# A change to a kernel

A Trainium2 kernel in Tile. Each change is traced through the code before it is run; then its result is given, and at the end why.

## The inputs

From the reference program:

~~~python
D_MODEL = 1024
BATCH = 1
SEQ = 128
DEPTH = 2
DEC_BATCH = 1
DEC_SEQ = 512
PAST_LEN = 128
GRID_W = 64
N_MIXERS = 2
N_FOURIER_LAYERS = (DEPTH + 1) // 2
N_NA_LAYERS = DEPTH // 2
N_HEADS = 16
HEAD_DIM = D_MODEL // N_HEADS
N_FOURIER_GROUPS = 8
FOURIER_GROUP_DIM = D_MODEL // N_FOURIER_GROUPS
WIN_ROWS_MAX = 8
WIN_COLS = 16
D_FF = 2816
N_MOD = 9
RMS_EPS = 1e-6
kernel_name = "hybrid_fnet_natten_macaron_step"
_drawn_inputs = setup_inputs
def setup_inputs(seed: int = 0) -> dict:
    key = jax.random.key(seed)
    ks = jax.random.split(key, 18)
    f32 = jnp.float32
    def nrm(k, shape, scale):
        return jax.random.normal(k, shape, f32) * scale
    return {
        "x_prompt": nrm(ks[0], (BATCH, SEQ, D_MODEL), 1.0),
        "x_sample": nrm(ks[1], (DEC_BATCH, DEC_SEQ, D_MODEL), 1.0),
        "cache_k": nrm(ks[2], (DEC_BATCH, N_NA_LAYERS, N_HEADS, PAST_LEN, HEAD_DIM), 1.0),
        "cache_v": nrm(ks[3], (DEC_BATCH, N_NA_LAYERS, N_HEADS, PAST_LEN, HEAD_DIM), 1.0),
        "c": nrm(ks[4], (DEC_BATCH, D_MODEL), 1.0),
        "c_ctx": nrm(ks[5], (D_MODEL,), 1.0),
        "w_mod": nrm(ks[6], (DEPTH, D_MODEL, N_MOD * D_MODEL), 0.5 * D_MODEL ** -0.5),
        "b_mod": nrm(ks[7], (DEPTH, N_MOD * D_MODEL), 0.01),
        "norm_pre": 1.0 + nrm(ks[8], (DEPTH, 3, D_MODEL), 0.02),
        "norm_post": 1.0 + nrm(ks[9], (DEPTH, 3, D_MODEL), 0.02),
        "ffn_w1": nrm(ks[10], (DEPTH, 2, D_MODEL, 2 * D_FF), D_MODEL ** -0.5),
        "ffn_w2": nrm(ks[11], (DEPTH, 2, D_FF, D_MODEL), D_FF ** -0.5),
        "four_w_in": nrm(ks[12], (N_FOURIER_LAYERS, D_MODEL, D_MODEL), D_MODEL ** -0.5),
        "four_w_out": nrm(ks[13], (N_FOURIER_LAYERS, D_MODEL, D_MODEL), D_MODEL ** -0.5),
        "na_w_qkv": nrm(ks[14], (N_NA_LAYERS, D_MODEL, 3 * D_MODEL), D_MODEL ** -0.5),
        "na_w_out": nrm(ks[15], (N_NA_LAYERS, D_MODEL, D_MODEL), D_MODEL ** -0.5),
        "na_rpb": nrm(ks[16], (N_NA_LAYERS, N_HEADS, 2 * WIN_ROWS_MAX - 1, 2 * WIN_COLS - 1), 0.02),
    }
def setup_inputs(seed=0):
    import zlib
    import numpy as np
    out = dict(_drawn_inputs(seed))
    spreads = {}
    factors = {'b_mod': 2.987, 'norm_post': 5.421, 'na_rpb': 8.0}
    for name, (base, spread) in spreads.items():
        noise = np.random.default_rng([zlib.crc32(name.encode()), seed]).standard_normal(out[name].shape)
        drawn = base * np.exp(spread * noise) if base else spread * noise
        out[name] = __import__('jax').numpy.asarray(drawn.astype(out[name].dtype))
    for name, factor in factors.items():
        out[name] = (out[name] * factor).astype(out[name].dtype)
    return out
~~~

## The kernel

This version passes the check below. Parts that the changes do not touch are left out, as marked.

~~~python
from contextlib import ExitStack
from functools import partial
import numpy as np
import concourse.bacc as bacc
import concourse.bass as bass
import concourse.tile as tile
from concourse import mybir
from concourse.bass_utils import run_bass_kernel_spmd
from concourse.masks import make_identity
F32 = mybir.dt.float32
F32R = mybir.dt.float32r
AF = mybir.ActivationFunctionType
ALU = mybir.AluOpType
PSUM = bass.MemoryType.PSUM
P = 128
D = 1024
NCH = D // P
LAT = 512
CTX = 128
TOK = LAT + CTX
HALF = TOK // 2
DEPTH = 2
DFF = 2816
NF = DFF // P
HEADS = 16
HD = 64
QUADS = 4
GRID_W = 64
ROWS = 8
WIN = 16
GROUP = 128
EPS = 1e-6
MASKED = -1e30
UNIT = 1024
NWU = 6
NRAW = 4
NBLK = 20
SLICES = ((0, 4), (4, 8), (8, 12), (12, 16), (16, 22))
FAST = range(4, NF)
LATE = (NF - 2, NF - 1)
BEHIND = (36, 12, 28, 32, 12, 8)
BANKS = {"main": 4, "score": 2, "turn": 1, "sum": 1}
TEMPS = {"square": (2, TOK), "total": (2, TOK), "rms": (2, 3 * P), "left": (4, 384), "right": (3, 384)}
SEGS = (
# ... lines 45 to 47 left out
SPAN = ((0, HALF), (HALF, TOK))
BOTH = ((0, 0), (1, 0), (0, 1), (1, 1))
BM = 896
KL = 640
QUERY_SEGS = (((0, HALF, 64),), ((HALF, 448, HALF + 64), (448, LAT, 0)))
KEY_SEGS = (((0, P, P), (P, HALF, 3 * P)), ((HALF, 384, HALF + 256), (384, LAT, 0)))
BLOCK_KEYS = (slice(0, 3), slice(3, 0, -1), slice(2, 5), slice(0, 5, 2))
BLOCK_BIAS = (slice(0, 5, 2), slice(3, 6), slice(4, 7), slice(3, 6))
TAKEN = (
# ... lines 57 to 61 left out
QKV_ORDER = [("q", 0), ("k", 0), ("q", 1), ("k", 1), ("v0", 1), ("v1", 1), ("v0", 0), ("v1", 0), ("v0", 1), ("v1", 1)]
# ... lines 63 to 66 left out
QKV = list(dict.fromkeys(QKV_ORDER))
def queries(pair, p0):
    return pair[0][:, p0 * LAT : (p0 + 1) * LAT]
class Hidden:
    def __init__(self, block, quads):
        self.new, self.quads, self.blocks = block, quads, {}
    def block(self, part, c, half):
        key = (part, c // 4, half) if self.quads else (part, c // 2)
        if key not in self.blocks:
            self.blocks[key] = self.new(F32R).rearrange("p (c t) -> p c t", c=4 if self.quads else 2)
        return self.blocks[key]
    def at(self, part, c, half, n=1):
        b = self.block(part, c, half)
        if self.quads:
            return b[:, c % 4 : c % 4 + n, :]
        lo, hi = SPAN[half]
        return b[:, c % 2 : c % 2 + n, lo:hi]
    def chunk(self, c, half):
        return self.at(0, c, half)[:, 0, :], self.at(1, c, half)[:, 0, :]
    def tokens(self, part, c, a, b):
        return self.block(part, c, 0)[:, c % 2, a:b]
class Kernel:
    def __init__(self, ctx, tc, io, subs=6):
        self.tc, self.nc, self.io, self.subs = tc, tc.nc, io, subs
        pool = lambda name, bufs, **k: ctx.enter_context(tc.tile_pool(name=name, bufs=bufs, **k))
        self.keep = pool("keep", 1)
        self.raw = pool("raw", NRAW)
        self.wts = pool("wts", NWU)
        self.blkp = pool("blk", NBLK)
        self.dram = pool("dram", 1, space=bass.MemoryType.DRAM)
        self.tmp = pool("tmp", 1)
        self.small = pool("small", 8)
        self.psum = pool("psum", 8, space=PSUM)
# ... lines 100 to 108 left out
        self.woven = []
        self.latest = None
        self.xs = {}
        self.hs = {n: Hidden(self.ring, n % 3 != 1) for n in range(DEPTH * 3)}
        self.fast, self.mixed = {}, []
    def name(self, what):
        self.serial += 1
        return f"{what}_{self.serial}"
    def bank(self, kind="main"):
        return self.psum.tile([P, 512], F32, tag=kind, name=self.name(kind), bufs=BANKS[kind])
    def temp(self, kind):
        n, width = TEMPS[kind]
        return self.tmp.tile([P, width], F32, tag=kind, name=self.name(kind), bufs=n)
    def ring(self, dt):
        return self.blkp.tile([P, 2 * TOK], dt, tag="blk", name=self.name("ring"))
    def col(self, n):
        return self.small.tile([P, n], F32, tag=f"col{n}", name=self.name("col"))
    def raw_tile(self, src, width=UNIT):
        t = self.raw.tile([P, UNIT], F32, tag="raw", name=self.name("raw"))[:, :width]
        self.nc.sync.dma_start(out=t, in_=src)
        return t
    def unit(self, i, ahead=3):
        while self.sent <= min(i + ahead, len(self.units) - 1):
            self.split_done[self.sent] = self.send(*self.units[self.sent])
            self.sent += 1
        return self.split_done[i]
    def send(self, kind, src):
        nc, two, one = self.nc, slice(512, UNIT), slice(0, 512)
        at = slice(0, UNIT)
# ... lines 138 to 140 left out
        elif kind == "sums":
            up, gate = self.raw_tile(src), self.fast["gate"]
            raw = self.raw.tile([P, UNIT], F32, tag="raw", name=self.name("sums"))
# ... lines 144 to 157 left out
        else:
            hi, lo = (self.wts.tile([P, UNIT], F32R, tag=tag, name=self.name(tag))[:, :n] for tag in ("hi", "lo"))
# ... lines 160 to 166 left out
    def mix(self):
        raw = self.mixed.pop(0)
        hi, lo = (self.ring(F32R)[:, :UNIT] for _ in range(2))
        self.split(hi, lo, raw)
        return hi, lo
    def behind(self, n=1):
        for _ in range(n):
            if self.background:
                self.background.pop(0)()
    def split(self, hi, lo, src):
        a = self.nc.scalar.activation(hi, src, AF.Copy)
        return a, self.nc.vector.tensor_tensor(lo, src, hi.bitcast(F32), op=ALU.subtract)
    def behind_of(self, *instructions):
        stack = ExitStack()
        for i in instructions:
            stack.enter_context(self.tc.issue_after(i.ins))
        return stack
    def mm3(self, out, whi, wlo, xhi, xlo, start, stop, more=False):
        mm = partial(self.nc.tensor.matmul, skip_group_check=True) if more else self.nc.tensor.matmul
        mm(out, whi, xhi, start=start, stop=False)
        mm(out, whi, xlo, start=False, stop=False)
        self.latest = mm(out, wlo, xhi, start=False, stop=stop)
        self.tick(3 * 0.46 * max(256, out.free_size()))
    def tick(self, ns):
        self.now += ns
        for half in (0, 1):
            while self.side[half] and self.side[half][0] <= self.now:
                self.step(half)
        while self.woven and self.due <= self.now:
            self.due += self.pace
            self.woven.pop(0)()
    def step(self, half):
        due, gen = self.side[half]
        wait = next(gen, None)
        self.side[half] = None if wait is None else (max(due, 0) + wait, gen)
    def launch(self, half, gen, wait):
        assert self.side[half] is None
        self.normed[half] = [False, False]
        self.side[half] = (self.now + wait, gen)
    def finish(self, half):
        while self.side[half]:
            self.step(half)
    def proj(self, w, at, half, ktiles=NCH, kind="main"):
        ps = self.bank(kind)
        for k in range(ktiles):
            a = at(k)
            self.mm3(ps[:, :HALF], w[0][:, a : a + P], w[1][:, a : a + P], *self.h.chunk(k, half), k == 0, k == ktiles - 1)
        return ps
    def multi(self, ws, half):
        pss = [self.bank() for _ in ws]
        for k in range(NCH):
            a = k * P
            for w, ps in zip(ws, pss):
                self.mm3(ps[:, :HALF], w[0][:, a : a + P], w[1][:, a : a + P], *self.h.chunk(k, half),
                         k == 0, k == NCH - 1)
        return pss
    def setup(self):
        nc, io, keep = self.nc, self.io, self.keep
        self.y = keep.tile([P, NCH, TOK], F32, name="y")
        self.wide = keep.tile([P, 2, D], F32, name="wide")
        self.vec = keep.tile([P, DEPTH * 120], F32, name="vec")
        self.sk = keep.tile([P, NCH, 2], F32, name="sk")
        self.mod = keep.tile([P, DEPTH, 2, 72], F32, name="mod")
        self.coef = keep.tile([P, DEPTH, 3, 3, 2, NCH], F32, name="coef")
        self.ones = keep.tile([P, P], F32, name="ones")
        self.ident = keep.tile([P, P], F32, name="ident")
        self.mean = keep.tile([P, 1], F32, name="mean")
        self.power = keep.tile([P, 3], F32, name="power")
        self.junk = keep.tile([P, D], mybir.dt.bfloat16, name="junk")
# ... lines 236 to 245 left out
    def begin(self):
# ... lines 247 to 251 left out
        next(chain)
        ps = self.bank("turn")
        sel = self.ident.rearrange("p (j r) -> p j r", j=4)[:, :, :2]
        for idx in (1, 0):
            out = ps[:, idx * 256 : (idx + 1) * 256]
            for k in range(NCH):
                raw = self.wts.tile([P, UNIT], F32, tag=("hi", "lo")[k % 2], name=self.name("first"))
                load = nc.sync.dma_start(out=raw, in_=io["w_mod_k"][idx, k])
                for j in range(4):
                    self.latest = nc.tensor.matmul(out[32 * j : 32 * j + 32], self.conds[:, k, :],
                                                   raw[:, j * 256 : (j + 1) * 256], start=k == 0, stop=k == NCH - 1)
                if idx == 1 and k in (3, 5, 7):
                    next(chain)
                if idx == 0 and k == 4:
                    self.unit(0, 0)
            with self.tc.high_priority():
                rows = self.temp("left")[:, :256]
                nc.scalar.activation(rows, out, AF.Copy)
                turned = self.bank("score")[:, :16]
                for a in range(2):
                    nc.tensor.matmul(turned[:, a * 8 : a * 8 + 8].rearrange("p (j c) -> p j c", j=4),
                                     rows[:, a * P : (a + 1) * P], sel, start=True, stop=True)
                for cond in range(2):
                    m = self.mod[:, 0, cond, idx * NCH : (idx + 1) * NCH].rearrange("p (j a) -> p j a", a=2)
                    nc.vector.tensor_copy(m, turned.rearrange("p (a j c) -> p c j a", a=2, j=4)[:, cond])
                    self.coefs(0, idx, (cond,))
            with self.tc.high_priority():
                next(chain, None)
        with self.tc.issue_after(load.ins), self.tc.issue_after(self.shifted.ins):
            self.unit(0, 3)
            for c in range(0, NCH, 2):
# ... lines 283 to 312 left out
    def new_x(self, n):
        self.xs[n] = [self.ring(F32).rearrange("p (c t) -> p c t", c=2) for _ in range(NCH // 2)]
    def xpair(self, n, c, half):
        lo, hi = SPAN[half]
        return self.xs[n][c // 2][:, :, lo:hi]
    def bias_of(self, layer, idx):
        a = layer * 120 + idx * NCH
        return self.vec[:, a : a + NCH]
    def gain_of(self, layer, sub, post):
        a = layer * 120 + 72 + (24 if post else 0) + sub * NCH
        return self.vec[:, a : a + NCH]
    def gemv(self, raw, layer, j, conds=(0, 1)):
        for cond in conds:
            last = self.nc.vector.scalar_tensor_tensor(
                out=self.junk, in0=raw, scalar=1.0, in1=self.wide[:, cond, :],
                op0=ALU.mult, op1=ALU.mult, accum_out=self.mod[:, layer, cond, j : j + 1])
        return last
# ... lines 330 to 345 left out
    def pair(self, tile, c, half, n=2):
        lo, hi = SPAN[half]
        return tile[:, c : c + n, lo:hi]
    def sum_square(self, acc, src):
        nc = self.nc
        if acc is None:
            acc = self.temp("total").rearrange("p (c t) -> p c t", c=2)
            nc.scalar.activation(acc, src, AF.Square)
            return acc
        sq = self.temp("square").rearrange("p (c t) -> p c t", c=2)
        self.squared = nc.scalar.activation(sq, src, AF.Square)
        nc.vector.tensor_tensor(acc, acc, sq, op=ALU.add)
        return acc
    def weigh(self, layer, sub, half, m, acc):
        final = half == 1 and layer * 3 + sub == self.subs - 1 and m >= NCH - 2
        if final:
            sq = self.temp("square")[:, :HALF]
# ... lines 363 to 376 left out
    def inverse_rms(self, acc, root=2200, fold=1800):
# ... lines 378 to 380 left out
        if not final:
            with high():
                nc.vector.tensor_tensor(acc[:, 0], acc[:, 0], acc[:, 1], op=ALU.add)
            acc = [acc[:, 0]]
            yield fold
        in_turn = lambda: self.tc.issue_after(self.latest.ins) if self.latest else ExitStack()
        ps = self.bank("sum")
        cuts = (0, P, HALF - P)
        with in_turn():
            for j, t in enumerate(cuts):
                nc.tensor.matmul(ps[:, j : j + 1], acc[0][:, t : t + P], self.mean, start=True, stop=True)
        col = self.col(3)
        with high():
            self.summed = nc.vector.tensor_scalar_add(col, ps[:, :3], EPS)
            nc.gpsimd.tensor_tensor(col, col, self.power, op=ALU.pow)
        yield root
        ps = self.bank("sum")
        with in_turn():
            for j, t in enumerate(cuts):
                self.spread = nc.tensor.matmul(ps[:, t : t + P], col[:, j : j + 1].to_broadcast([P, P]), self.ident,
                                               start=True, stop=True)
        r = self.temp("rms")[:, :HALF]
        with high():
            nc.scalar.activation(r, ps[:, :HALF], AF.Copy)
        if final:
# ... lines 406 to 408 left out
    def pre(self, layer, sub, half, acc=None, fold=1800):
# ... lines 410 to 419 left out
        for c in range(0, NCH, 2):
            with high() if c == 0 else ExitStack():
                t = self.pair(self.y, c, half)
                nc.vector.tensor_tensor(t, self.xpair(n, c, half), rb.to_broadcast([P, 2, HALF]), op=ALU.mult)
# ... lines 424 to 433 left out
    def post(self, layer, sub, half, acc, last):
        nc = self.nc
        lo, hi = SPAN[half]
        r = yield from self.inverse_rms(acc, 2800 if half and sub != 1 else 2200)
        final = type(r) is tuple
        r, rp = r if final else (r, r)
        acc = None
        for c in range(0, NCH, 2):
            with self.tc.high_priority() if c == NCH - 2 else ExitStack():
                t = self.pair(self.y, c, half)
                engine, rb = (nc.gpsimd, r) if final and c == 2 else (nc.vector, rp)
                engine.tensor_tensor(t, t, rb[:, :HALF].unsqueeze(1).to_broadcast([P, 2, HALF]), op=ALU.mult)
                x = self.xpair(layer * 3 + sub + 1, c, half)
                engine.tensor_tensor(x, x, t, op=ALU.add)
                if last:
                    queue = nc.scalar if final and c == 2 else nc.sync
                    queue.dma_start(out=self.io["x_out"][:, c : c + 2, lo:hi], in_=x)
                else:
# ... lines 452 to 456 left out
    def ffn(self, layer, which, base, boundary):
# ... lines 458 to 462 left out
        def hidden(f, v, half):
            lo, hi = SPAN[half]
            self.split(g[f][:, 0, lo:hi], g[f][:, 1, lo:hi], v[:, :HALF])
        def w1(fs, half):
# ... lines 467 to 470 left out
            if len(fs) == 1 or n == half == 0:
                for f in fs:
                    for j in range(2):
                        w = self.unit(base + self.w1_at[f] + j)
                        with self.tc.issue_after(self.latest.ins):
                            pss.append(self.proj(w, lambda k: k * P, half, kind="score" if f == 2 else "main"))
            else:
                pss = self.multi([self.unit(base + self.w1_at[f] + j) for f in fs for j in range(2)], half)
            for i, f in enumerate(fs):
                gate, up = pss[2 * i], pss[2 * i + 1]
                s, v = self.temp("left"), self.temp("right")
                with self.tc.high_priority():
                    nc.scalar.activation(s[:, :HALF], gate[:, :HALF], AF.Silu)
                    nc.vector.tensor_tensor(v[:, :HALF], up[:, :HALF], s[:, :HALF], op=ALU.mult)
# ... lines 485 to 487 left out
        def part(i, k):
            return sums[i][0][:, k, :], sums[i][1][:, k, :]
        def combine(step):
            if step == 0:
                if n:
                    self.spilled = [self.dram.tile([P, 2 * TOK], F32, tag=f"spill{c}", name=self.name("spill"))
# ... lines 494 to 512 left out
        def product(f, ps, unit, at, x, start):
            w = mixes[f] if unit is None else self.unit(base + self.w1_at[f] + unit)
            for k in range(4):
                a = at + k * P
                self.mm3(ps, w[0][:, a : a + P], w[1][:, a : a + P], *x(k), start and k == 0, k == 3, not start)
        def w1_fast(f):
            g[f] = self.ring(F32R).rearrange("p (a t) -> p a t", a=2)
            late = f in LATE
            a, q = (self.temp("left")[:, :HALF] for _ in range(2))
            s, v = (self.temp("right")[:, :HALF] for _ in range(2))
            x, y, z = (self.bank(kind)[:, :HALF] for kind in ("main", "score", "main"))
            product(f, x, 0, 0, lambda k: self.h.chunk(k, 0), True)
            with high():
                nc.scalar.activation(a, x, AF.Copy)
            product(f, y, 1, 512, lambda k: part(2, k), True)
            with high():
                tt(q, y, a, op=ALU.subtract)
            product(f, z, 1, 0, lambda k: part(3, k), True)
            with high():
                tt(a, q, z, op=ALU.subtract)
            if not late:
                w = one(f, a, 2)
            product(f, x, 0, 512, lambda k: self.h.chunk(4 + k, 0), False)
            with high():
                nc.scalar.activation(s, x, AF.Silu)
            product(f, z, 2, 0 if late else 512, lambda k: part(4, k), False)
            with high():
                tt(v, q, z, op=ALU.subtract)
                tt(v, v, s, op=ALU.mult)
# ... lines 542 to 546 left out
        def one(f, a, unit):
            w = self.bank()[:, :HALF]
            product(f, w, unit, 0, lambda k: part(1, k), True)
            with high():
                tt(a, a, w, op=ALU.add)
            return w
        def two(f, a, q, w, unit, at):
            product(f, w, unit, at, lambda k: self.h.chunk(4 + k, 1), False)
            with high():
                nc.vector.scalar_tensor_tensor(out=q, in0=w, scalar=-1.0, in1=q, op0=ALU.mult, op1=ALU.subtract)
                nc.scalar.activation(q, q, AF.Silu)
                tt(a, a, q, op=ALU.mult)
                hidden(f, a, 1)
        def tail(f):
            a, q = kept[f]
            two(f, a, q, one(f, a, None), None, 512)
        acc = [None, None]
        seeded = {}
        def seed(s, half, m):
            lo, hi = SPAN[half]
            ps = seeded[s, half, m] = self.bank()
            with self.tc.high_priority():
                nc.scalar.activation(ps[:, :HALF], self.y[:, m, lo:hi], AF.Copy)
        def w2_part(ps, s, half, m, fs):
            f0, f1 = SLICES[s]
            lo, hi = SPAN[half]
            for f in fs:
                u, a = self.w2_tile(s, m, f - f0)
                w = self.unit(base + u)
                self.mm3(ps[:, :HALF], w[0][:, a : a + P], w[1][:, a : a + P],
                         g[f][:, 0, lo:hi], g[f][:, 1, lo:hi], f == f0 and s == 0, f == f1 - 1, s > 0)
        def w2(s, half, m):
            f0, f1 = SLICES[s]
            lo, hi = SPAN[half]
            fs = range(f0, f1)
            if f1 == NF and half == m == 0:
                for i in range(2):
                    w2_part(seeded[s, half, i], s, half, i, fs[:-1])
            ps = seeded.pop((s, half, m), None) or self.bank()
            w2_part(ps, s, half, m, fs[-1:] if f1 == NF and half == 0 and m < 2 else fs)
            with self.tc.high_priority():
                nc.scalar.activation(self.y[:, m, lo:hi], ps[:, :HALF], AF.Copy)
            if f1 == NF:
                acc[half] = self.weigh(layer, 2 * which, half, m, acc[half])
        passed = done = 0
        adds = [(a[0], half, a[1]) for op, a, half in self.ffn_plan if op == "w2" and a[0]]
        for op, a, half in self.ffn_plan:
            if op == "w2" and a[0]:
                while adds and len(seeded) < 2 and adds[0][0] == a[0]:
                    seed(*adds.pop(0))
            if op == "w1":
# ... lines 598 to 623 left out
    def plan_ffn(self):
# ... lines 625 to 646 left out
        for op, v, half in plan:
# ... lines 648 to 651 left out
            elif op == "w1":
                for f in v:
                    if f not in self.w1_at:
                        self.w1_at[f] = len(self.ffn_units)
                        self.ffn_units += [("w1", f, 0), ("w1", f, 1)]
            elif op == "w2" and v[0] not in self.w2_at:
                self.w2_at[v[0]] = len(self.ffn_units)
                f0, f1 = SLICES[v[0]]
                self.ffn_units += [("w2", f0, j) for j in range(f1 - f0)]
    def w2_tile(self, s, m, i):
        t = m * (SLICES[s][1] - SLICES[s][0]) + i
        return self.w2_at[s] + t // 8, t % 8 * P
    def list_units(self):
# ... lines 665 to 667 left out
        for i in range(DEPTH):
            for sub in range(3):
# ... lines 670 to 683 left out
                else:
                    self.units += [("plain", io["qkv"][QKV.index(key)]) for key in QKV_ORDER]
                    self.square_units("na_out")
    def square_units(self, name):
        self.units += [("block" if m >= NWU else "plain", self.io[name][m]) for m in range(NCH)]
    def out_proj(self, layer, base, boundary, rest=None):
# ... lines 690 to 693 left out
        if rest:
            for k in range(NCH):
                if k == NCH - 1:
                    rest()
                for m, half in order[:4]:
                    if k == 0:
                        early[m, half] = self.bank()
                    w, a = self.unit(base + m), k * P
                    self.mm3(early[m, half][:, :HALF], w[0][:, a : a + P], w[1][:, a : a + P],
                             *self.h.chunk(k, half), k == 0, k == NCH - 1)
        for m, half in order:
# ... lines 705 to 708 left out
            acc[half] = self.weigh(layer, 1, half, m, acc[half])
            if layer == 0 and half == 0 and m < 6:
                self.behind()
            if m == NCH - 1:
                boundary(half, acc[half])
    def fourier(self, base, boundary):
# ... lines 715 to 737 left out
        def zero(g0):
            ps = self.bank("sum")
            nc.tensor.matmul(ps[:, :8], cos, self.y[:, g0 : g0 + 4, 0 : LAT + 1 : LAT], start=True, stop=True)
            c = self.col(8)
            v = ps[:, :8].rearrange("p (g t) -> p g t", t=2)
            cc = c.rearrange("p (g t) -> p g t", t=2)
            nc.scalar.activation(cc[:, :, 0], v[:, :, 0], AF.Copy, scale=LAT ** -0.5)
            nc.scalar.activation(cc[:, :, 1], v[:, :, 1], AF.Copy, scale=CTX ** -0.5)
            for i in range(4):
                first[g0 + i] = (c[:, 2 * i : 2 * i + 1], c[:, 2 * i + 1 : 2 * i + 2])
        for half in (0, 1):
            lo, hi = SPAN[half]
            self.finish(half)
            for m0 in (0, 4):
                pss = self.multi([self.unit(base + m) for m in range(m0, m0 + 4)], half)
                with self.tc.high_priority():
                    for m, ps in zip(range(m0, m0 + 4), pss):
                        nc.scalar.activation(self.y[:, m, lo:hi], ps[:, :HALF], AF.Copy)
# ... lines 756 to 760 left out
        def channels(g):
# ... lines 762 to 765 left out
            v = self.ring(F32R)
            ps = self.bank("score")
            for t in range(2):
                nc.tensor.matmul(ps[:, t * P : (t + 1) * P], u[:, 4 + t * P : 4 + (t + 1) * P], cos, start=True, stop=True)
                nc.tensor.matmul(ps[:, (2 + t) * P : (3 + t) * P], lat[:, t * P : (t + 1) * P], sin, start=True, stop=True)
            pc = self.bank("turn")
            nc.tensor.matmul(pc[:64, :P], u[:, LAT + 1 : LAT + 65], cos, start=True, stop=True)
            nc.tensor.matmul(pc[64:127, :P], more[:, :63], sin, start=True, stop=True)
# ... lines 774 to 778 left out
        def positions(g):
            v, x = vs.pop(g)
            hi, lo = v[:, :512], v[:, 512:1024]
            pa, pb = self.bank(), self.bank()
            for ps, w, n, at in ((pa, even_w, 258, 0), (pb, odd_w, 256, 256)):
                for t in range(2):
# ... lines 785 to 789 left out
            y, a = self.y[:, g, :], self.temp("left")
            nc.scalar.activation(a[:, :257], pa[:, :257], AF.Identity, bias=f)
            nc.scalar.activation(h.tokens(0, g, LAT, TOK), pa[:, 384:512], AF.Identity, bias=fc)
            nc.vector.tensor_tensor(y[:, 4:260], a[:, :256], pb[:, :256], op=ALU.add)
            nc.vector.tensor_tensor(y[:, 260:LAT][:, ::-1], a[:, 4:256], pb[:, 4:256], op=ALU.subtract)
            nc.vector.tensor_tensor(y[:, 1:4][:, ::-1], a[:, 1:4], pb[:, 1:4], op=ALU.subtract)
            nc.vector.tensor_copy(y[:, :1], a[:, 256:257])
            nc.vector.scalar_tensor_tensor(out=h.tokens(1, g, LAT, TOK), in0=pa[:, 384:512], scalar=fc,
                                           in1=h.tokens(0, g, LAT, TOK).bitcast(F32), op0=ALU.add, op1=ALU.subtract)
            self.split(h.tokens(0, g, 0, LAT), h.tokens(1, g, 0, LAT), y[:, :LAT])
        channels(0)
        for g in range(NCH):
            if g + 1 < NCH:
                channels(g + 1)
            positions(g)
        self.out_proj(0, base + NCH + 2, boundary)
    def weave(self, parts, ns):
        assert not self.woven
        self.woven = parts
        self.pace = ns / max(1, len(parts))
        self.due = self.now + self.pace
    def flush(self):
        while self.woven:
            self.woven.pop(0)()
    def attention(self, base, boundary):
        nc, io = self.nc, self.io
        self.cache = [self.ring(F32)[:, :D] for _ in range(2)]
        for i in range(2):
            nc.sync.dma_start(out=self.cache[i], in_=io["cache"][:, i])
        at = {key: base + n for n, key in enumerate(QKV_ORDER)}
        early = {key: base + QKV_ORDER.index(key) for key in QKV_ORDER}
        pairs, values, ctx_qk = {}, {}, {}
        def open_pair(c):
            pairs[c] = tuple(self.ring(F32R) for _ in range(3))
        sides = [(slice(64 * p0, 64 * p0 + 64), slice(64 - 64 * p0, 128 - 64 * p0)) for p0 in range(2)]
        def query(c, half, ps):
            qs = [queries(pairs[c], p0) for p0 in range(2)]
            base = SPAN[half][0]
            for lo, hi, to in QUERY_SEGS[half]:
                for p0, (rows, other) in enumerate(sides):
                    nc.scalar.activation(qs[p0][rows, to : to + hi - lo], ps[rows, lo - base : hi - base], AF.Copy,
                                         scale=HD ** -0.5)
            if half:
                ctx_qk[c] = self.temp("rms")
                for p0, (rows, other) in enumerate(sides):
                    q = ctx_qk[c][:, p0 * P : (p0 + 1) * P]
                    nc.gpsimd.memset(q[other], 0.0)
                    nc.scalar.activation(q[rows], ps[rows, LAT - HALF : HALF], AF.Copy, scale=HD ** -0.5)
            for lo, hi, to in QUERY_SEGS[half]:
                for p0, (rows, other) in enumerate(sides):
                    q = qs[p0][:, to : to + hi - lo]
                    nc.vector.scalar_tensor_tensor(out=q[other], in0=ps[rows, lo - base : hi - base], scalar=HD ** -0.5,
                                                   in1=q[rows].bitcast(F32), op0=ALU.mult, op1=ALU.subtract)
        def cached(c):
            for p0, (rows, other) in enumerate(sides):
                cache = self.cache[0][rows, c * P : (c + 1) * P]
                k = pairs[c][1 + p0][rows]
                nc.scalar.activation(k[:, 2 * P : 3 * P], cache, AF.Copy)
                nc.gpsimd.tensor_tensor(k[:, KL + 2 * P : KL + 3 * P], cache, k[:, 2 * P : 3 * P].bitcast(F32),
                                        op=ALU.subtract)
        def key(c, half, ps):
            ks = pairs[c][1:]
            base = SPAN[half][0]
            for lo, hi, to in KEY_SEGS[half]:
                for p0, (rows, other) in enumerate(sides):
                    nc.scalar.activation(ks[p0][rows, to : to + hi - lo], ps[rows, lo - base : hi - base], AF.Copy)
            for lo, hi, to in KEY_SEGS[half]:
                for p0, (rows, other) in enumerate(sides):
                    nc.vector.tensor_tensor(ks[p0][rows, KL + to : KL + to + hi - lo], ps[rows, lo - base : hi - base],
                                            ks[p0][rows, to : to + hi - lo].bitcast(F32), op=ALU.subtract)
            if half:
                kx = ctx_qk[c][:, 2 * P :]
                nc.vector.tensor_copy(kx, ps[:, LAT - HALF : HALF])
                nc.sync.dma_start(out=io["k_out"][c], in_=kx)
        def double(c):
            for p0, (rows, other) in enumerate(sides):
                k = pairs[c][1 + p0]
                nc.vector.tensor_copy(k[other], k[rows])
        def qk(c):
            open_pair(c)
            cached(c)
            for which, put in (("q", query), ("k", key)):
                for half in (0, 1):
                    ps = self.proj(self.unit(at[which, c]), lambda kk: kk * P, half)
                    with self.tc.high_priority():
                        put(c, half, ps)
            double(c)
        def v_out(quad, t, ps):
            for i, v in enumerate(values[quad]):
                nc.vector.tensor_copy(v[:, t, :], ps[:, i * P : (i + 1) * P])
                if t == 4:
                    nc.sync.dma_start(out=io["v_out"][2 * quad + i], in_=v[:, t, :])
        def v_tiles(quad, ts, at=at, bank="main"):
            if quad not in values:
                kind = ("total", "square")[quad % 2]
                values[quad] = [self.temp(kind).rearrange("p (t d) -> p t d", t=5) for _ in range(2)]
            w = [self.unit(at["v0", quad]), self.unit(at["v1", quad])]
            for t in ts:
                ps = self.bank(bank)
                for kk in range(NCH):
                    a = [self.h.tokens(part, kk, t * P, (t + 1) * P) for part in range(2)]
                    ww = w[kk // 4]
                    ws = slice((kk % 4) * 256, (kk % 4) * 256 + 256)
                    self.mm3(ps[:, :256], a[0], a[1], ww[0][:, ws], ww[1][:, ws], kk == 0, kk == NCH - 1)
                v_out(quad, t, ps)
        def products(jobs, half=None):
            todo = []
            for job in jobs:
                if job[0] == "v":
                    quad, t = job[1:]
                    todo.append((self.bank("score"), [self.unit(early["v0", quad]), self.unit(early["v1", quad])], t))
                else:
                    todo.append((self.bank(), self.unit(early[job]), None))
            for k in range(NCH):
                for ps, w, t in todo:
                    if t is None:
                        a = k * P
                        self.mm3(ps[:, :HALF], w[0][:, a : a + P], w[1][:, a : a + P], *self.h.chunk(k, half),
                                 k == 0, k == NCH - 1)
                    else:
                        a = [self.h.tokens(part, k, t * P, (t + 1) * P) for part in range(2)]
                        ws = slice((k % 4) * 256, (k % 4) * 256 + 256)
                        self.mm3(ps[:, :256], *a, w[k // 4][0][:, ws], w[k // 4][1][:, ws], k == 0, k == NCH - 1)
            def put(part=slice(None)):
                with self.tc.high_priority():
                    for job, (ps, w, t) in list(zip(jobs, todo))[part]:
                        if t is None:
                            {"q": query, "k": key}[job[0]](job[1], half, ps)
                        else:
                            v_out(job[1], t, ps)
            return put
        steps = self.attend(pairs, ctx_qk, values)
        period = lambda c: [part for step in steps[5 * c : 5 * c + 5] for part in step]
        qk_ns, v_ns = 4 * 8 * 3 * 147.0, 8 * 3 * 118.0
        self.finish(0)
        for c in (0, 1):
            open_pair(c)
        put = products([("q", 0), ("k", 0), ("q", 1), ("k", 1)], 0)
        for quad in (1, 0):
            while not self.normed[1][1 - quad]:
                self.step(1)
            if quad == 0:
                with self.behind_of(self.summed, self.squared):
                    put(slice(2))
            v_tiles(quad, (0, 1), early, "score")
        self.finish(1)
        with self.behind_of(*self.ready):
            for c in (0, 1):
                cached(c)
            put(slice(2, 4))
        products([("q", 0), ("k", 0), ("v", 0, 3), ("v", 0, 4)], 1)()
        double(0)
        v_tiles(0, (2,), early, "score")
        plan = {0: (1, (2, 3, 4)), 2: (2, (0, 1)), 3: (2, (2, 3, 4)), 4: (3, (0, 1)), 5: (3, (2, 3, 4))}
        for c in range(NCH - 1):
            quad, ts = plan.get(c, (0, ()))
            self.weave(period(c), (qk_ns if c else qk_ns / 2) + len(ts) * v_ns)
            if c in (3, 5):
                v_tiles(quad, ts)
            if c:
                qk(c + 1)
            else:
                for which, put in (("q", query), ("k", key)):
                    ps = self.proj(self.unit(early[which, 1]), lambda kk: kk * P, 1)
                    with self.tc.high_priority():
                        put(1, 1, ps)
                double(1)
            if ts and c not in (3, 5):
                v_tiles(quad, ts)
            self.flush()
        def parts_of(c):
            for half in (0, 1):
                self.split(self.h.at(0, c, half), self.h.at(1, c, half), self.pair(self.y, c, half, 1))
        for c in range(NCH - 2):
            parts_of(c)
        steps[5 * NCH - 4].append(partial(parts_of, NCH - 2))
        self.weave([part for step in steps[5 * NCH - 5 :] for part in step], 9000)
        def rest():
            self.flush()
            parts_of(NCH - 1)
        self.out_proj(1, base + len(QKV_ORDER), boundary, rest)
    def attend(self, pairs, ctx_qk, v):
        nc, io = self.nc, self.io
        state = {}
        def softmax(w, key, L, mx, src, sign):
            sm = self.col(1)
            nc.scalar.activation(L[:, :w], src, AF.Exp, bias=mx, scale=sign, accum_out=sm)
            nc.vector.reciprocal(sm, sm)
            state[key] = L, sm, w
        def scores(c, b, p0):
            if b == 0:
                state["bm", p0] = self.raw_tile(io["bias"][2 * c + p0], BM)
            tiles = lambda x: x.rearrange("p (c t) -> p c t", t=P)
            ps = self.bank("score")
            o = tiles(ps[:, :384])
            q = queries(pairs[c], p0)[:, b * P : (b + 1) * P]
            for part in range(2):
                k = tiles(pairs[c][1 + p0])[:, 5 * part : 5 * part + 5]
                nc.tensor.matmul(o, q, k[:, BLOCK_KEYS[b]], start=part == 0, stop=part == 1)
            L = self.temp("left")
            mx = self.col(1)
            nc.vector.tensor_tensor_reduce(out=tiles(L), in0=o, in1=tiles(state["bm", p0])[:, BLOCK_BIAS[b]],
                                           scale=-1.0, scalar=3e38, op0=ALU.add, op1=ALU.min, accum_out=mx)
            softmax(384, (c, b, p0), L, mx, L, -1.0)
        def ctx_scores(c, b, p0):
            ps = self.bank("score")
            qk = ctx_qk[c]
            nc.tensor.matmul(ps[:, :P], qk[:, p0 * P : (p0 + 1) * P], qk[:, 2 * P :], start=True, stop=True)
            L = self.temp("left")
            mx = self.col(1)
            nc.vector.tensor_reduce(out=mx, in_=ps[:, :P], axis=mybir.AxisListType.X, op=ALU.max)
            nc.vector.tensor_scalar_mul(mx, mx, -1.0)
            softmax(P, (c, b, p0), L, mx, ps[:, :P], 1.0)
        def scale(c, b):
            for p0 in range(2):
                L, sm, w = state[c, b, p0]
                nc.scalar.activation(L[:, :w], L[:, :w], AF.Copy, scale=sm)
        def turn(c, b, p0):
            L, sm, w = state.pop((c, b, p0))
            pt = self.bank("turn")
            for i in range(w // P):
                nc.tensor.transpose(pt[:, i * P : (i + 1) * P], L[:, i * P : (i + 1) * P], self.ident)
            ptb = self.temp("right")
            nc.scalar.activation(ptb[:, :w], pt[:, :w], AF.Copy)
            state["t", c, b, p0] = ptb
        def take(c, b):
            ptb = [state.pop(("t", c, b, p0)) for p0 in range(2)]
            cache_v = self.cache[1][:, c * P : (c + 1) * P]
            if b in (0, "c"):
                state["o"] = self.bank("sum")
            taken = ((0, 0, P, ((0, 4),)),) if b == "c" else TAKEN[b]
            for at, q0, nq, tiles in taken:
                for n, (i, k) in enumerate(tiles):
                    for p0 in range(2):
                        ds = slice(64 * p0, 64 * p0 + 64)
                        nc.tensor.matmul(state["o"][ds, q0 : q0 + nq],
                                         cache_v[:, ds] if k is None else v[c // 2][c % 2][:, k, ds],
                                         ptb[p0][:, i * P + at : i * P + at + nq], start=n == 0,
                                         stop=n == len(tiles) - 1)
            if b == 3:
                nc.vector.tensor_copy(self.y[:, c, :LAT], state["o"])
            if b == "c":
                nc.vector.tensor_copy(self.y[:, c, LAT:], state["o"][:, :P])
        blocks = [(c, b) for c in range(NCH) for b in (0, 1, 2, 3, "c")]
        steps = []
        for n in range(len(blocks) + 2):
            parts = []
            if 1 <= n <= len(blocks):
                parts.append(partial(scale, *blocks[n - 1]))
            if n < len(blocks):
                c, b = blocks[n]
                parts += [partial(ctx_scores if b == "c" else scores, c, b, p0) for p0 in range(2)]
            if n >= 2:
                parts.append(partial(take, *blocks[n - 2]))
            if 1 <= n <= len(blocks):
                parts += [partial(turn, *blocks[n - 1], p0) for p0 in range(2)]
            if n < 35 and n % 3 == 0:
                parts.append(self.behind)
            steps.append(parts)
        return steps
    def run(self):
        nc = self.nc
        self.list_units()
        self.setup()
        self.begin()
        for layer in range(DEPTH):
            for idx in range(9):
                if layer == 0 and idx < 2:
                    continue
                for f in range(NCH):
                    def job(layer=layer, idx=idx, f=f):
                        j = idx * NCH + f
                        self.gemv(self.raw_tile(self.io["w_mod_t"][layer, j]), layer, j)
                        if f == NCH - 1:
                            self.coefs(layer, idx)
                    self.background.append(job)
        for n in range(self.subs):
            layer, sub = divmod(n, 3)
            def chain(half, acc, n=n):
                last = n == self.subs - 1
                acc = yield from self.post(*divmod(n, 3), half, acc, last)
                if not last:
                    yield from self.pre(*divmod(n + 1, 3), half, acc)
            def boundary(half, acc, chain=chain):
                self.launch(half, chain(half, acc), 2000)
            self.h = self.hs[n]
            if sub == 1:
                self.xs[n + 1] = self.xs[n]
            if sub != 1:
                self.ffn(layer, sub // 2, self.bases[n], boundary)
            elif layer == 0:
                self.fourier(self.bases[n], boundary)
            else:
                self.attention(self.bases[n], boundary)
        assert self.subs < DEPTH * 3 or not self.background
        for half in (0, 1):
            self.finish(half)
def host_inputs(x_prompt, x_sample, cache_k, cache_v, c, c_ctx, w_mod, b_mod, norm_pre, norm_post,
                ffn_w1, ffn_w2, four_w_in, four_w_out, na_w_qkv, na_w_out, na_rpb):
    as_np = lambda a: np.asarray(a)
    cont = np.ascontiguousarray
    f32 = np.float32
    out = {}
    lat = as_np(x_sample).reshape(ROWS, GRID_W, D).transpose(1, 0, 2).reshape(LAT, D)
    x = np.concatenate([lat, as_np(x_prompt).reshape(CTX, D)], axis=0)
    out["x"] = cont(x.T.reshape(NCH, P, TOK).transpose(1, 0, 2))
    conds = np.stack([as_np(c).reshape(D), as_np(c_ctx).reshape(D)], axis=0)
    out["conds"] = cont(conds.reshape(2, NCH, P).transpose(2, 1, 0))
    out["cond_rows"] = conds
    vec = [np.concatenate([as_np(b_mod)[i].reshape(72, P), as_np(norm_pre)[i].reshape(24, P),
                           as_np(norm_post)[i].reshape(24, P)], axis=0) for i in range(DEPTH)]
    out["vec"] = cont(np.concatenate(vec, axis=0).T)
    wm = as_np(w_mod)
    out["w_mod_t"] = cont(wm.transpose(0, 2, 1).reshape(DEPTH, 72, P, D))
    out["w_mod_k"] = cont(wm[0][:, : 2 * D].reshape(NCH, P, 2, D).transpose(2, 0, 1, 3))
    w1 = as_np(ffn_w1).reshape(DEPTH, 2, NCH, P, 2, NF, P)
    out["w1"] = cont(w1.transpose(0, 1, 5, 4, 3, 2, 6).reshape(DEPTH, 2, NF, 2, P, UNIT))
    w2 = as_np(ffn_w2).reshape(DEPTH, 2, NF, P, NCH, P)
    parts = []
    for f0, f1 in SLICES:
        t = w2[:, :, f0:f1].transpose(0, 1, 4, 2, 3, 5).reshape(DEPTH, 2, f1 - f0, 8, P, P)
        parts.append(t.transpose(0, 1, 2, 4, 3, 5).reshape(DEPTH, 2, f1 - f0, P, UNIT))
    out["w2"] = cont(np.concatenate(parts, axis=2))
    square = lambda w, n: w.reshape(NCH, P, n, P).transpose(2, 1, 0, 3).reshape(n, P, UNIT)
    out["four_in"] = cont(square(as_np(four_w_in)[0], NCH))
    out["four_out"] = cont(square(as_np(four_w_out)[0], NCH))
    out["na_out"] = cont(square(as_np(na_w_out)[0], NCH))
    qkv = as_np(na_w_qkv)[0]
    wq, wk = (square(qkv[:, i * D : (i + 1) * D], NCH) for i in range(2))
    wv = qkv[:, 2 * D :].reshape(2, 4, P, 4, 256).transpose(3, 0, 2, 1, 4).reshape(4, 2, P, UNIT)
    out["qkv"] = cont(np.stack([{"q": wq, "k": wk, "v0": wv[:, 0], "v1": wv[:, 1]}[kind][j] for kind, j in QKV]))
    ck = as_np(cache_k)[0, 0].reshape(NCH, 2, CTX, HD).transpose(1, 3, 0, 2).reshape(P, D)
    cv = as_np(cache_v)[0, 0].transpose(1, 0, 2).reshape(CTX, D)
    out["cache"] = cont(np.stack([ck, cv], axis=1))
    rpb = as_np(na_rpb)[0]
    bm = np.full((HEADS, P, BM), MASKED, f32)
    bm[:, :, 512:640] = 0.0
    for qi in range(P):
        row = qi % ROWS
        end = (48, (0,), 56 + qi // ROWS) if qi < 64 else (0, (256,), qi // ROWS - 8)
        for key0, tiles, col in (end, (0, (640, 384), 8 + qi // ROWS), (0, (640, 768), 8 + qi // ROWS)):
            start = min(max(col - WIN // 2, 0), GRID_W - WIN)
            for kc in range(start, start + WIN):
                tile_, at = divmod((kc - key0) * ROWS, P)
                at += tiles[tile_]
                bm[:, qi, at : at + ROWS] = rpb[:, 7 - row : 15 - row, kc - col + WIN - 1]
    out["bias"] = bm
    n = np.arange(LAT)
    pos = (n % ROWS) * GRID_W + n // ROWS
    wave = lambda fn, a, b, n: fn(2 * np.pi * (np.outer(a, b) % n) / n) / np.sqrt(n)
    small = np.zeros((P, 3, P))
    ch = np.arange(GROUP)
    small[:, 0], small[:, 1] = wave(np.cos, ch, ch, GROUP), wave(np.sin, ch, ch, GROUP)
    p = np.arange(CTX)
    small[:64, 2] = wave(np.cos, np.arange(1, 65), p, CTX)
    small[64:127, 2] = -wave(np.sin, np.arange(1, 64), p, CTX)
    out["dft_small"] = small.reshape(P, 384).astype(f32)
    even, odd = pos[4:260], pos[np.r_[0:4, 8:260]]
    sums = wave(np.cos, even, pos[np.r_[4:260, 0, 0]], LAT)
    diffs = -wave(np.sin, odd, pos[4:260], LAT)
    big = np.zeros((2, P, UNIT))
    big[0, :, :516] = sums.reshape(2, P, 258).transpose(1, 0, 2).reshape(P, 516)
    big[1, :, :512] = diffs.reshape(2, P, 256).transpose(1, 0, 2).reshape(P, 512)
    out["dft"] = big.astype(f32)
    return out
OUTS = {"x_out": (P, NCH, TOK), "k_out": (NCH, P, CTX), "v_out": (NCH, CTX, P)}
def host_outputs(r):
    x = r["x_out"].transpose(1, 0, 2).reshape(D, TOK).T
    y_prompt = x[LAT:].reshape(1, CTX, D)
    y_sample = x[:LAT].reshape(GRID_W, ROWS, D).transpose(1, 0, 2).reshape(1, LAT, D)
    new_k = r["k_out"].reshape(HEADS, HD, CTX).transpose(0, 2, 1).reshape(1, 1, HEADS, CTX, HD)
    new_v = r["v_out"].reshape(NCH, CTX, 2, HD).transpose(0, 2, 1, 3).reshape(1, 1, HEADS, CTX, HD)
    return tuple(np.ascontiguousarray(a) for a in (y_prompt, y_sample, new_k, new_v))
def build(arrays, subs=6):
    nc = bacc.Bacc("TRN2", target_bir_lowering=False, num_devices=1, dynamic_dma_scratch_size=1024)
    io = {k: nc.dram_tensor(f"in_{k}", a.shape, mybir.dt.from_np(a.dtype), kind="ExternalInput").ap()
          for k, a in arrays.items()}
    for k, s in OUTS.items():
        io[k] = nc.dram_tensor(k, s, F32, kind="ExternalOutput").ap()
    with tile.TileContext(nc) as tc, ExitStack() as ctx:
        Kernel(ctx, tc, io, subs).run()
    return nc
def kernel(**inputs):
    arrays = host_inputs(**inputs)
    nc = build(arrays)
    r = run_bass_kernel_spmd(nc, [{f"in_{k}": a for k, a in arrays.items()}], core_ids=[0])
    return host_outputs(r.results[0])
~~~

## The check

Each version is built for the chip and then run in the instruction-level simulator with its race detector on. The run must end, and the outputs must be finite and agree with the reference within bounds. A version can fail by a data race, a semaphore race, a deadlock, NaN or inf, wrong values, a read of memory that it has not written, or a refusal by the build. The simulator fills memory that was never written with NaN and refuses most reads of bytes that still belong to an earlier tile. Tile gives a tile its slot at its first write; tiles of one tag take their slots in the order in which the code first writes them, while other ready work may be reordered; a deadlock over slots is found when the kernel is built. The race detector takes semaphore waits and drains, with what follows from them, as order. Queue order serves between TensorE's matmuls and transposes, except in the row-tile case below; on another engine it does not order a compute instruction's write after an earlier compute instruction's read, whatever the distance. It also counts as data races, when nothing orders them, two engines on one PSUM bank and 32-partition quadrant, reads included; two matmuls from different row tiles of one tiling mode into one bank and quadrant; and two Pool instructions in which different Q7 cores both read or both write the same 16 partitions, the cores being counted from each operand's start partition. A wait on an engine's compute instruction covers its earlier compute instructions. Most reads of SBUF or PSUM bytes last written under another tensor's name are refused, padding included.

## Change 1, to the kernel above

~~~diff
--- before.py
+++ after.py
@@ -937,7 +937,8 @@
             for c in (0, 1):
                 cached(c)
             put(slice(2, 4))
-        products([("q", 0), ("k", 0), ("v", 0, 3), ("v", 0, 4)], 1)()
+        with self.behind_of(self.latest):
+            products([("q", 0), ("k", 0), ("v", 0, 3), ("v", 0, 4)], 1)()
         double(0)
         v_tiles(0, (2,), early, "score")
         plan = {0: (1, (2, 3, 4)), 2: (2, (0, 1)), 3: (2, (2, 3, 4)), 4: (3, (0, 1)), 5: (3, (2, 3, 4))}
@@ -1006,7 +1007,8 @@
                 nc.scalar.activation(L[:, :w], L[:, :w], AF.Copy, scale=sm)
         def turn(c, b, p0):
             L, sm, w = state.pop((c, b, p0))
-            pt = self.bank("turn")
+            spare = p0 and blocks.index((c, b)) < 5 * NCH - 6
+            pt = self.bank("main" if spare else "turn")
             for i in range(w // P):
                 nc.tensor.transpose(pt[:, i * P : (i + 1) * P], L[:, i * P : (i + 1) * P], self.ident)
             ptb = self.temp("right")
~~~

### Trace

1. Hunk 1 wraps `products([("q", 0), ("k", 0), ("v", 0, 3), ("v", 0, 4)], 1)()` in `behind_of(self.latest)`: scheduling edges on TensorE, with two main and two score banks inside. Hunk 2 lets `turn` take its bank from tag "main" (4 slots) instead of "turn" (1 slot) when `p0` is 1 and the block index is below 34. The shape stays [128, 512] fp32, one 2 KiB bank.

2. Hunk 1, operand: `behind_of` evaluates `i.ins`. `self.latest` is set in `mm3` from a matmul and is already used as `self.latest.ins` in `w1`, so the type fits. The argument is evaluated once at entry; later `mm3` calls inside the block do not change it.

3. Hunk 1, cycle? The captured matmul was traced earlier, the last printed setter being `v_tiles(0, (0, 1), early, "score")`. Could it depend on something in the block? It writes a score bank first written before the two score banks of `products`, and those wait for it, never the reverse. Both `side` generators are exhausted by `finish(0)` and `finish(1)`, and `woven` is empty until the first `weave`, so ticks inside trace nothing extra. The `put` instructions run on ScalarE, VectorE, GpSimd or DMA, and get no edge from this `behind_of`, whose instruction is on TensorE. The lines of `send` are partly left out, but anything it traces on TensorE would also be a later instruction. All edges point backward: no cycle.

4. Hunk 2, the index: `blocks` has 8*5 = 40 entries and is bound before any woven part runs. For (0, 0), index 0, `p0` = 0 gives `spare` = 0, "turn"; `p0` = 1 gives "main". Index 20, (4, 0), does the same. Index 33, (6, 3), is the last with main; 34, (6, "c"), and 39 use "turn".

5. Where do those turns run? Step n turns block n-1. `period(c)` for c = 0..6 covers steps 0..34, turning blocks 0..33, and each trip ends with `flush()`. The final weave starts at step 35, block 34. So does any main turn meet `out_proj`, whose `rest` path holds `early[m, half]` in four main banks at once? The remaining steps are traced there by `tick`, after its `mm3` calls, and from the fourth call on all four are open; a main turn there would wait for a bank held by its own successors. The bound 34 excludes exactly those turns.

6. Main slots in the loop: `proj` or `v_tiles` holds one main bank; `tick` after an `mm3` may pop a turn. A woven part itself calls no `mm3`, so nothing nests further. Each turn's copy into `ptb` follows at once in code. At most two main tiles are live in code order against four slots.

7. Can that copy stall? "right" has 3 slots. Step n runs `take` of block n-2 before the two turns of block n-1, freeing the two older `ptb` tiles first. Their users precede the new turns in code, and `take` needs values and a sum bank from earlier code. `v_out` may wait on a reused "total" or "square" tile, yet the takes that free it lead back only to turns already traced or independent of that wait. No slot cycle appears.

8. Contents: the transposes write `pt[:, :w]`, w = 384 or 128, and the copy reads `:w`. No unwritten column is read. They are full 128-row fp32 operations, so no second row tile enters the bank, and Tile orders TensorE against ScalarE there.

9. Written bits: the Trainium skill's PSUM page says a starting matmul clears the whole bank's bits on the 32-partition quadrants it writes, and ScalarE writes set none. `seed` copies into a main bank and `w2_part` then accumulates with start false when `s > 0`, so columns 0..319 must have bits set. After a turn, columns may be clear. Does a seed inherit such a bank? Between the last main turn and the final FFN, `out_proj` opens four main banks together, necessarily all four slots, and each gets a start matmul over `:HALF`, setting 0..319. The 256-wide `v_tiles` residue is repaired there as well. Layer 0's FFNs precede attention.

10. Values: the same transposes feed the same `ptb`; `take` is unchanged. The new edges alter order only.

11. The riskiest access is the main-tag transpose, for slot deadlock and stale bits. `blocks.index((c, b)) < 5 * NCH - 6` closes the first, and the four simultaneous `early` banks close the second. No fault remains on the printed lines; the forecast is a pass.

Verdict before the run: it passes the check (chance of passing: 90 in 100).

### Result

The version passed the check. It also gave the right result on a Trainium2 chip.

## Why change 1 passed

A near version deadlocked:

~~~text
DeadlockException: Deadlock detected!
Tile main_2886_19261 (needed by I-19262, InstMatmult from kernel.py::1012) is waiting for a slot of tag 'main' of pool 'psum' (bufs=4); all of that tag's slots are held by main_2858_19186, main_2862_19198, main_2876_19230, main_2882_19251.
Tile left_2902_19325 (needed by I-19327, InstCustomDveAnt from kernel.py::992) is waiting for a slot of tag 'left' of pool 'tmp' (bufs=4); all of that tag's slots are held by left_2851_19116, left_2873_19224, left_2889_19273, left_2893_19285.
[cut]
~~~

From that version to this one:

~~~diff
--- before.py
+++ after.py
@@ -1008,5 +1008,6 @@
         def turn(c, b, p0):
             L, sm, w = state.pop((c, b, p0))
-            pt = self.bank(("turn", "main")[p0])
+            spare = p0 and blocks.index((c, b)) < 5 * NCH - 6
+            pt = self.bank("main" if spare else "turn")
             for i in range(w // P):
                 nc.tensor.transpose(pt[:, i * P : (i + 1) * P], L[:, i * P : (i + 1) * P], self.ident)
~~~

The easiest break is slots of tag "main", of which `BANKS` gives four. In the loop over `range(NCH - 1)`, `proj` or `v_tiles` holds one, and a woven `turn` frees its own with the copy into `ptb`. Each trip ends in `self.flush()`, and steps 0 to 34 turn blocks 0 to 33.

The last weave starts at step 35, which turns block 34, and runs inside `self.out_proj(1, base + len(QKV_ORDER), boundary, rest)`. There `early[m, half] = self.bank()` holds four main banks through `k == NCH - 1`. Those groups need `parts_of(NCH - 1)`, traced by `rest()`, and so the last pair's `take`, which needs its turns.

`blocks.index((c, b)) < 5 * NCH - 6` is a bound of 34, so blocks 34 to 39 stay on "turn". The near version used `("turn", "main")[p0]` throughout. Its message has an `InstMatmult`, by its place the `nc.tensor.transpose` in `turn`, waiting for main with all four slots held. The holders are likely the four `early` banks, and the wait on "left" likely follows, since untransposed `L` tiles keep their slots. The deciding rule, slots waited for in a cycle, comes from code and message.

The trace in hindsight. The forecast was right. Step 5 decided it: 40 blocks, 42 steps, the loop's weaves covering steps 0 to 34, and the bound 34 excluding the turns run inside `out_proj`. The near version's deadlock confirms that danger. Step 3 rested partly on left-out lines of `send`, and steps 5 and 9 take the four entries of `order[:4]` as distinct although `order` is left out. The pass settles the doubts over a TensorE edge cycle and the "right" slots for the build. The right result on the chip agrees with step 9 on the written bits before `seed`, without isolating it.

To carry over. When interleaved work is moved to another PSUM tag, find every place where it is traced and count the slots the surrounding code holds open there; if those holders take all of that tag's slots and can close only after the moved work, keep it off that tag there.
